# A change to a kernel

A Trainium2 kernel in raw Bass. Each change is traced through the code before it is run; then its result is given, and at the end why.

## The inputs

From the reference program:

~~~python
D_MODEL = 2048
BATCH = 1
SEQ = 512
DEPTH = 1
DEC_BATCH = 8
DEC_SEQ = 4
PAST_LEN = 2048
PAGE_SIZE = 128
A_HEADS = 16
A_HEAD_DIM = 64
A_WIDTH = A_HEADS * A_HEAD_DIM
DECAY_RANK = 64
ICLR_RANK = 64
A_COLS = 4 * A_WIDTH + DECAY_RANK + ICLR_RANK
GN_EPS = 64e-5
B_HEADS = 16
B_KV_HEADS = 4
B_GROUP = B_HEADS // B_KV_HEADS
B_HEAD_DIM = 64
B_WIDTH = B_HEADS * B_HEAD_DIM
B_KV_WIDTH = B_KV_HEADS * B_HEAD_DIM
B_COLS = 2 * B_WIDTH + 6 * B_KV_WIDTH + 3 * B_HEADS
CMP_BLOCK = 32
CMP_STRIDE = 16
SEL_BLOCK = 64
N_SELECT = 16
N_LOCAL = 2
WINDOW = 512
Q_BLOCK = 128
SEL_Q_BLOCK = 16
FORCED_SCORE = 1e4
ATTN_SCALE = B_HEAD_DIM ** -0.5
IN_COLS = A_COLS + B_COLS + 2 * D_MODEL
RMS_EPS = 1e-6
NEG = -1e30
kernel_name = 'hybrid_rwkv7_nsa_step'
~~~

The reference program's inputs, by name, type and shape:

~~~text
x_prompt: float32 [1, 512, 2048]
x_sample: float32 [8, 4, 2048]
cache_cmp_kv: float32 [1, 160, 128, 2, 4, 64]
cache_sel_kv: float32 [1, 160, 128, 2, 4, 64]
cache_win_kv: float32 [1, 8, 512, 2, 4, 64]
state_rwkv: float32 [1, 8, 16, 64, 64]
state_shift: float32 [1, 8, 4224]
page_table: int32 [8, 16]
norm_in: float32 [1, 2048]
w_in: float32 [1, 2048, 11952]
mu_shift: float32 [1, 4224]
w0: float32 [1, 1024]
w_up: float32 [1, 64, 1024]
a0: float32 [1, 1024]
a_up: float32 [1, 64, 1024]
k_k: float32 [1, 1024]
k_a: float32 [1, 1024]
r_k: float32 [1, 16, 64]
gn_w: float32 [1, 1024]
gn_b: float32 [1, 1024]
cmp_pos_k: float32 [1, 32, 64]
cmp_pos_v: float32 [1, 32, 64]
w_cmp_k: float32 [1, 64, 64]
w_cmp_v: float32 [1, 64, 64]
w_pa: float32 [1, 1024, 2048]
w_pb: float32 [1, 1024, 2048]
w_o: float32 [1, 2048, 2048]
norm_out: float32 [2048]
~~~

## The kernel

This version passes the check below. Parts that the changes do not touch are left out, as marked.

~~~python
from contextlib import ExitStack
import numpy as np
import concourse.bass as bass
from concourse import mybir
F32 = mybir.dt.float32
F32R = mybir.dt.float32r
I32 = mybir.dt.int32
ALU = mybir.AluOpType
ACT = mybir.ActivationFunctionType
AX = mybir.AxisListType
P = 128
D_MODEL = 2048
KD = D_MODEL // P
SEQ, DEC_B, DEC_T = 512, 8, 4
NS = DEC_B * DEC_T
NT = SEQ + NS
HALF = NT // 2
# ... lines 18 to 36 left out
    def link(ins):
        count[0] += 1
        ins.then_inc(sem, 1)
        eng.wait_ge(sem, count[0])
        return ins
# ... lines 42 to 44 left out
    link.restart = restart
# ... lines 46 to 62 left out
PIECES = 8
# ... lines 64 to 85 left out
class Projection:
    def __init__(self, nc, A, T, acc):
        sem = nc.alloc_semaphore
        self.nc, self.A, self.T, self.acc = nc, A, T, acc
# ... lines 90 to 100 left out
    def high(self, act, h):
# ... lines 102 to 104 left out
        self.nc.scalar.activation(self.T.Wh[h % N_SPLIT][:, :, :], self.T.raw[h % N_RAW][:, :, :], ACT.Copy)\
# ... lines 106 to 112 left out
    def piece(self, pe, g):
        s, part = divmod(g, PIECES)
# ... lines 115 to 117 left out
        if part == 0 and s >= 2:
            pe.wait_ge(self.evac_done, s - 1)
        hi, lo, acc = T.Wh[h % N_SPLIT], T.Wl[h % N_SPLIT], self.acc[s % 2]
        for k in (2 * part, 2 * part + 1):
            if s == 0:
                pe.wait_ge(self.x_ready, k + 1)
            for m, (w, x) in enumerate(((hi, T.xh), (hi, T.xl), (lo, T.xh))):
                for c in range(2):
                    ins = self.nc.tensor.matmul(acc[:, c, 0:HALF], w[:, k % KH, :], x[:, k, c * HALF:(c + 1) * HALF],
# ... lines 127 to 129 left out
    def evacuate(self, act, s, dst, scale=1.0):
        act.wait_ge(self.half_done, 2 * s + 2)
        self.nc.scalar.activation(dst.rearrange("p (a n) -> p a n", a=2), self.acc[s % 2][:, :, 0:HALF],
                                  ACT.Copy, scale=scale).then_inc(self.evac_done, 1)
# ... lines 134 to 140 left out
LAST_TOKENS = slice(SEQ - 1, NT, 4)
# ... lines 142 to 189 left out
    n, done, out, held, holder, bank = {"act": 0, "dve": 0}, {}, {}, {}, {}, {}
# ... lines 191 to 197 left out
def rwkv(nc, A, T, block):
    place, done_at, out_at, held, bank_of = job_tables()
    with ExitStack() as ctx:
        sb = lambda name, shape: ctx.enter_context(nc.sbuf_tensor(name, shape, F32))
        sem = nc.alloc_semaphore
        bank = ctx.enter_context(nc.psum_tensor("rbank", [P, 4, 512], F32))
# ... lines 204 to 206 left out
        with ExitStack() as early:
            own = lambda name, shape: early.enter_context(nc.sbuf_tensor(name, shape, F32))
            xT = own("xT", [P, KD, NT])
            sq, rs = [own(f"sq{j}", [P, NT]) for j in range(2)], own("rs", [P, NT])
# ... lines 211 to 231 left out
        S, Sd, S_nat = [sb(f"S{j}", [P, P]) for j in range(2)], sb("Sd", [P, P]), sb("S_nat", [P, P])
# ... lines 233 to 241 left out
        squared, ssum, rs_ready, xT_ready = sem("squared"), sem("ssum"), sem("rs_ready"), sem("xT_ready")
# ... lines 243 to 246 left out
        par_ready, scaled, mixed, lora_ready, tanh_done = (
            sem("r_" + n) for n in ("par_ready", "scaled", "mixed", "lora_ready", "tanh_done"))
# ... lines 249 to 293 left out
        def _(pool):
# ... lines 295 to 303 left out
            def send_tail(i, p):
                taken(pool, (i, "tail"))
                of = lambda name, rows: A[name][rows, 0:4 * A_WIDTH].rearrange("a (f p c) -> a f p c", f=4, p=8)[:, :, p, :]
                pool.dma_start(of("p_shift", slice(0, 1)), tail[0:1, :, :]).then_inc(tail_sent, 16)
                pool.dma_start(of("s_shift", slice(0, DEC_B)), tail[1:N_LAST, :, :]).then_inc(tail_sent, 16)
# ... lines 309 to 348 left out
        def _(dve):
# ... lines 350 to 355 left out
            link(v.reciprocal(rs[:, :], rs[:, :]))
# ... lines 357 to 387 left out
            dve.wait_ge(scaled, 1)
            mix(lora_in, lora, lora_mu[:, 0:1], lora_shift).then_inc(lora_ready, 1)
            def mix_pieces(p):
                def one(f):
                    dve.wait_ge(scaled, 1 + 4 * p + f + 1)
# ... lines 393 to 395 left out
            def operand_pieces(i, p):
# ... lines 397 to 413 left out
                def inverse(q):
                    if q == 0:
                        dve.wait_ge(knorm_sqrt, p + 1)
                    link(v.reciprocal(rn[:, q * P:(q + 1) * P], rn[:, q * P:(q + 1) * P]))
# ... lines 418 to 442 left out
            def normal_pieces(i):
                def inverse(q):
                    if q == 0:
                        dve.wait_ge(std_ready, i)
                    cols = slice(q * P, (q + 1) * P)
                    link(v.reciprocal(osd[:, cols], osd[:, cols]))
                def scaled():
# ... lines 450 to 456 left out
                return [*[lambda q=q: inverse(q) for q in range(4)], scaled, shifted, gate_it]
            for i in range(8):
# ... lines 459 to 469 left out
                over = lambda t: t[:, None, :].to_broadcast([P, NCH, CH])
# ... lines 471 to 484 left out
                def g_quarter(q):
                    dve.wait_ge(pe_jobs, done_at[i, f"G{q}"])
                    src = bank[:, bank_of[i, f"G{q}"], :].rearrange("p (n c) -> p n c", c=P)
                    tt(G[:, q % 2, 4 * (q // 2):4 * (q // 2) + 4, :], src,
                       m_G[:, None, :].to_broadcast([P, 4, P]), ALU.mult).then_inc(ev_dve, 1)
# ... lines 490 to 525 left out
                for n in range(NCH):
# ... lines 527 to 541 left out
                    for h, hp in enumerate((slice(0, CH), slice(CH, P))):
# ... lines 543 to 561 left out
        def _(act):
            f = nc.scalar.activation
            two = lambda t: t[:, :].rearrange("p (a n) -> p a n", a=2)
            for k in range(KD):
# ... lines 566 to 569 left out
                f(sq[k % 2][:, :], xT[:, k, :], ACT.Square).then_inc(squared, 1)
            act.wait_ge(ssum, KD)
            act.wait_ge(eps_ready, 1)
            f(two(rs), acc[0][:, :, 0:HALF], ACT.Sqrt, bias=eps[:, 0:1], scale=1.0 / D_MODEL).then_inc(rs_ready, 1)
            W.high(act, 0)
            for k in range(KD):
                act.wait_ge(xT_ready, k + 1)
                f(xh[:, k, :], xT[:, k, :], ACT.Copy).then_inc(xh_ready, 1)
# ... lines 578 to 580 left out
            def evacuate(s):
# ... lines 582 to 596 left out
                W.evacuate(act, s, dst, scale=HD ** -0.5 if c in Q_CHUNKS else 1.0)
# ... lines 598 to 609 left out
            def out(i, name, dst, src=None, func=ACT.Copy, **kw):
# ... lines 611 to 613 left out
            def scale_shift(p, fld):
                if fld == 0:
                    act.wait_ge(W.evac_done, seq_of[24 + p] + 1)
                f(u4[:, fld, :], in4[:, fld, :], ACT.Identity, scale=par2[:, p, fld:fld + 1]).then_inc(scaled, 1)
# ... lines 618 to 621 left out
            def head_zw(i, p):
                act.wait_ge(mixed, 4 * p + 2)
                f(sqk[:, :], u4[:, K_, 0:SEQ], ACT.Square, scale=par[:, p, KK_K:KK_K + 1]).then_inc(sqk_ready, 1)
                b = bank_of[i, "zw"]
                out(i, "zw", two(sw), bank[:, b:b + 2, 0:HALF], ACT.Sigmoid, bias=par[:, p, W0:W0 + 1])
            def head_za(i, p):
                b = bank_of[i, "za"]
                out(i, "za", two(a), bank[:, b:b + 2, 0:HALF], ACT.Sigmoid, bias=par[:, p, A0:A0 + 1])
# ... lines 630 to 633 left out
            def head_exps(i, p):
                act.wait_ge(cum_ready, p + 1)
                act.wait_ge(pe_jobs, done_at[i, "knorm"])
                f(Ei[:, :], cum[:, :], ACT.Exp, scale=-DECAY_SCALE).then_inc(exps_ready, 1)
                f(E0[:, :], E0[:, :], ACT.Exp, scale=DECAY_SCALE).then_inc(exps_ready, 1)
                act.wait_ge(exps_ready, 3 * p + 1)
                f(E1[:, :], cum[:, :], ACT.Exp, scale=DECAY_SCALE).then_inc(exps_ready, 1)
# ... lines 641 to 649 left out
            f(lora[:, :], lora_in[:, :], ACT.Identity, scale=lora_omu[:, 0:1]).then_inc(scaled, 1)
# ... lines 651 to 665 left out
            def squared_rest(i):
                taken(act, (i, "mean"))
                f(osq[:, :], oc[:, :], ACT.Square).then_inc(sq_ready, 1)
# ... lines 669 to 677 left out
            for i in range(8):
# ... lines 679 to 720 left out
                for h, name in enumerate(("W2a", "W2b")):
                    last = f(UV[0:CH, 0, h * CH:(h + 1) * CH], bank[0:CH, bank_of[i, name], 0:CH], ACT.Copy, scale=-1.0)
# ... lines 723 to 743 left out
        def _(pe):
            mm = nc.tensor.matmul
            pe.wait_ge(ones_set, 1)
            for k in range(KD):
                pe.wait_ge(squared, k + 1)
                for h in range(2):
                    ins = mm(acc[0][:, h, 0:HALF], ones[:, :], sq[k % 2][:, h * HALF:(h + 1) * HALF],
# ... lines 751 to 768 left out
            def head(name, i, p):
                job(i, name)
                if name in ("zw", "za"):
                    if name == "zw":
                        pe.wait_ge(wup_in[p % 2], 16 * (p // 2 + 1))
                    rows = slice(0, HD) if name == "zw" else slice(HD, P)
                    for h in range(2):
                        ins = mm(bank[:, bank_of[i, name] + h, 0:HALF], wup[p % 2][rows, :],
                                 lora[rows, h * HALF:(h + 1) * HALF], start=True, stop=True)
# ... lines 778 to 789 left out
            H = (slice(0, CH), slice(CH, P))
# ... lines 791 to 932 left out
def rest(nc, A, T, block):
# ... lines 934 to 937 left out
    with ExitStack() as ctx:
        sb = lambda name, shape: ctx.enter_context(nc.sbuf_tensor(name, shape, F32))
        ps = lambda name, shape: ctx.enter_context(nc.psum_tensor(name, shape, F32))
        sem = nc.alloc_semaphore
# ... lines 942 to 1021 left out
        def _(act):
# ... lines 1023 to 1039 left out
            def copies(s):
                n = s - FIRST
                act.wait_ge(full_tp, n + 1)
                f(u_tail[:, n * P:(n + 1) * P], tps[0:NS, 0:P], ACT.Copy).then_inc(tail_ev, 1)
                if n >= 2:
                    act.wait_ge(tok_out[n % 2], 16 * 2 * (n // 2))
                f(u_tok[n % 2][:, :, :], tpf[n % 2][:, :, :], ACT.Copy).then_inc(full_ev, 1)
            def compressed(b):
                n = place_of[b]
                act.wait_ge(proj_mm, n + 1)
                if b == DEC_B:
                    N = SEQ // STRIDE
                    f(kp_k[:, :, :], ps_c[:, 0:2, 0:N], ACT.Copy)
                    f(kp_v[:, :, :], ps_c[0:N, 2:4, :], ACT.Copy).then_inc(kv_ready, 1)
# ... lines 1054 to 1056 left out
                else:
                    if n:
                        act.wait_ge(kv_sent, 32 * n)
                    f(kv[:, :, :], ps_c[:, :, :], ACT.Copy).then_inc(kv_ready, 1)
# ... lines 1061 to 1082 left out
        def _(dve):
# ... lines 1084 to 1089 left out
            def weighted(s, pos, src, dst):
# ... lines 1091 to 1108 left out
            def sample_step(b, s):
# ... lines 1110 to 1114 left out
                weighted(s, pos_s, X[b % 2][:, :, s, :], lambda half: C[half][:, :].rearrange("p (q x) -> p q x", q=N_PAGES))
# ... lines 1116 to 1123 left out
            def prompt_step(k, s):
# ... lines 1125 to 1128 left out
                weighted(s, pos_w[:, k], src, lambda half: C[half][:, 0:2 * N].rearrange("p (g n) -> p g n", g=2))
# ... lines 1130 to 1144 left out
        def _(pe):
# ... lines 1146 to 1160 left out
            def product(b):
# ... lines 1162 to 1173 left out
                else:
                    pe.wait_ge(pooled_ready, b + 1)
                    x, k, v = pooled[b % 2], slice(0, HD), slice(HD, P)
# ... lines 1177 to 1192 left out
def rwkv_samples(nc, A, ctx):
    sb = lambda name, shape: ctx.enter_context(nc.sbuf_tensor(name, shape, F32))
    sem = nc.alloc_semaphore
    X = sb("sx", [P, DEC_T, 6, HD])
    tab = sb("stab", [P, 5, HD])
    S, prod = (sb(n, [P, HD, HD]) for n in ("sS", "s_prod"))
    w, kraw, sq, kk, b, k2, rk, o, gate = (
        sb("s_" + n, [P, DEC_T, HD]) for n in ("w", "kraw", "sq", "kk", "b", "k2", "rk", "o", "gate"))
# ... lines 1201 to 1205 left out
    o_done, sent, state_in = sem("s_o_done"), sem("s_sent"), sem("s_state_in")
    last_dim = lambda t, i: t[:, i, None, :].to_broadcast([P, HD, HD])
    over_j = lambda t: t[:, :, None].to_broadcast([P, HD, HD])
    over_d = lambda t: t[:, :, None].to_broadcast([P, DEC_T, HD])
    over_t = lambda k: tab[:, None, k, :].to_broadcast([P, DEC_T, HD])
# ... lines 1211 to 1216 left out
    def store(eng):
        eng.wait_ge(stepped, 1)
        eng.dma_start(A["s_rwkv"], S[:, :, :]).then_inc(sent, 16)
        eng.wait_ge(o_done, 1)
        eng.dma_start(A["oS"].rearrange("h n d -> (h n d)").rearrange("(p n) -> p n", p=P),
                      o[:, :, :].rearrange("p t d -> p (t d)")).then_inc(sent, 16)
        eng.wait_ge(sent, 32)
    def act_before(act):
        f = nc.scalar.activation
        act.wait_ge(loaded, 32)
        f(w[:, :, :], sw, ACT.Exp, scale=DECAY_SCALE).then_inc(act_done, 1)
# ... lines 1228 to 1230 left out
    def act_after(act):
        act.wait_ge(var_in, 1)
        nc.scalar.activation(var[:, :], var[:, :], ACT.Sqrt, bias=eps[:, 0:1], scale=1.0 / HD).then_inc(act_done, 1)
    def pool_steps(pool, between):
# ... lines 1235 to 1239 left out
        def link(ins):
            chained(ins)
            between()
        def row_sums(out):
            n = HD // 2
            while n > 1:
                link(tt(prod[:, :, 0:n], prod[:, :, 0:n], prod[:, :, n:2 * n], ALU.add))
                n //= 2
            return tt(out, prod[:, :, 0], prod[:, :, 1], ALU.add)
        for t in range(DEC_T):
            link(tt(prod[:, :, :], S[:, :, :], last_dim(kk, t), ALU.mult))
# ... lines 1251 to 1254 left out
            link(tt(prod[:, :, :], over_j(v[:, t, :]), last_dim(k2, t), ALU.mult))
            link(tt(S[:, :, :], S[:, :, :], prod[:, :, :], ALU.add))
            link(tt(prod[:, :, :], over_j(sa), last_dim(b, t), ALU.mult))
            link(tt(S[:, :, :], S[:, :, :], prod[:, :, :], ALU.subtract))
            link(tt(prod[:, :, :], S[:, :, :], last_dim(X[:, t], 0), ALU.mult))
# ... lines 1260 to 1266 left out
    def dve_before(dve):
        link = same_engine(dve, chain)
# ... lines 1269 to 1271 left out
        link(tt(sq[:, :, :], kraw[:, :, :], kraw[:, :, :], ALU.mult))
        link(red(ss[:, :], sq[:, :, :]))
# ... lines 1274 to 1276 left out
        link(stt(out=k2[:, :, :], in0=k2[:, :, :], scalar=1.0, in1=k, op0=ALU.add, op1=ALU.mult))
        dve.wait_ge(act_done, 2)
        link(vv.reciprocal(ss[:, :], ss[:, :]))
# ... lines 1280 to 1292 left out
    def dve_after(dve):
        link = same_engine(dve, chain)
# ... lines 1295 to 1298 left out
        link(tt(sq[:, :, :], oc[:, :, :], oc[:, :, :], ALU.mult))
        red(var[:, :], sq[:, :, :]).then_inc(var_in, 1)
        dve.wait_ge(act_done, 4)
        link(vv.reciprocal(var[:, :], var[:, :]))
# ... lines 1303 to 1331 left out
    engine = {"C": "dve", "S0": "dve", "S1": "dve", "CT": "act", "T0": "act", "T1": "dve", "O": "dve"}
    place, done, out, bank, held = {}, {}, {}, {}, {}
# ... lines 1334 to 1342 left out
def attend_prompt(nc, A, T, block):
    place, done_at, out_at, bank_of, held = prompt_jobs()
    with ExitStack() as ctx:
        sb = lambda name, shape: ctx.enter_context(nc.sbuf_tensor(name, shape, F32))
        sem = nc.alloc_semaphore
        bank = ctx.enter_context(nc.psum_tensor("a_bank", [P, 4, 512], F32))
# ... lines 1349 to 1356 left out
        S, PT = ([sb(f"a_{n}{j}", [P, 2, SEQ]) for j in range(2)] for n in ("S", "PT"))
# ... lines 1358 to 1360 left out
        part, tiny = [sb(f"a_part{j}", [P, HD]) for j in range(2)], sb("a_tiny", [P, 1])
# ... lines 1362 to 1368 left out
        chain, sent, stored = sem("a_chain"), sem("a_sent"), [sem(f"a_stored{j}") for j in range(2)]
# ... lines 1370 to 1389 left out
        def _(sp):
# ... lines 1391 to 1419 left out
            for w in range(len(ROWS)):
                last = N_TILE * w + N_TILE - 1
                if w % REP == 0 and w:
# ... lines 1423 to 1425 left out
                    sp.dma_start(A["obN"][:, :, g * REP * HD:(g + 1) * REP * HD],
                                 out[g % 2][:, :, :, :].rearrange("p t r d -> p t (r d)")).then_inc(sent, 16)
# ... lines 1428 to 1432 left out
            sp.dma_start(A["obN"][:, :, 3 * REP * HD:], out[1][:, :, :, :].rearrange("p t r d -> p t (r d)")).then_inc(sent, 16)
            store_samples(sp)
            sp.wait_ge(sent, 16 * G_KV)
# ... lines 1436 to 1458 left out
        def _(act):
# ... lines 1460 to 1481 left out
            def exps(u):
                w, t = divmod(u, N_TILE)
                for k in range(2):
                    background(place[f"S{k}", u])
                    taken(act, (f"S{k}", u))
                    f(S[u % 2][:, k, 0:keys(t)], S[u % 2][:, k, 0:keys(t)], ACT.Exp, scale=-1.0,
                      bias=mx[:, u % 4, k:k + 1], accum_out=sums[:, u % 4, k:k + 1]).then_inc(exp_done, 1)
            def row_exps(w):
                background(place["C", w])
                taken(act, ("C", w))
                for t in range(N_TILE):
                    f(Sc[w % 2][:, t, :], Sc[w % 2][:, t, :], ACT.Exp, scale=-1.0, bias=cmx[:, w % 2, t:t + 1],
                      accum_out=csum[:, w % 2, t:t + 1]).then_inc(c_exp, 1)
                act.wait_ge(c_exp, N_TILE * (w + 1))
                f(csum[:, w % 2, :], csum[:, w % 2, :], ACT.Identity, bias=tiny[:, 0:1]).then_inc(csum_ready, 1)
            def row_turned(w):
                background(place["CT", w])
                act.wait_ge(pe_jobs, done_at["CT", w])
                f(PTc[w % 2][:, :, :], bank[:, bank_of["CT", w], 0:P].rearrange("p (t n) -> p t n", t=N_TILE), ACT.Copy)\
# ... lines 1501 to 1516 left out
            for u in range(NU):
# ... lines 1518 to 1524 left out
                f(PT[u % 2][:, 0, 0:keys(t)], bank[:, bank_of["T0", u], 0:keys(t)], ACT.Copy).then_inc(ev_act, 1)
                act.wait_ge(inv_ready, u + 1)
                act.wait_ge(cinv_ready, w + 1)
                f(coef[:, u % 4, 0:1], inv[:, u % 4, 1:2], ACT.Identity, scale=gates[:, t, 32 + w:33 + w])
                f(coef[:, u % 4, 1:2], cinv[:, w % 2, t:t + 1], ACT.Identity, scale=gates[:, t, w:w + 1])\
# ... lines 1530 to 1541 left out
        def _(dve):
            v = nc.vector
            link = same_engine(dve, chain)
            def maxes(u):
                w, t = divmod(u, N_TILE)
                for k in range(2):
                    job = (f"S{k}", u)
                    dve.wait_ge(pe_jobs, done_at[job])
                    v.tensor_tensor_reduce(
                        out=S[u % 2][:, k, 0:keys(t)], in0=bank[:, bank_of[job], 0:keys(t)],
                        in1=bias[w % 2][:, SEQ - keys(t):SEQ], scale=-1.0, scalar=3e38,
                        op0=ALU.add, op1=ALU.min, accum_out=mx[:, u % 4, k:k + 1]).then_inc(ev_dve, 1)
            def row_maxes(w):
                dve.wait_ge(pe_jobs, done_at["C", w])
                for t in range(N_TILE):
                    last = v.tensor_tensor_reduce(
                        out=Sc[w % 2][:, t, :], in0=bank[:, bank_of["C", w], t * N_CMP_PAD:(t + 1) * N_CMP_PAD],
                        in1=cbias[w % 2][:, t, :], scale=-1.0, scalar=LOWEST,
                        op0=ALU.add, op1=ALU.min, accum_out=cmx[:, w % 2, t:t + 1])
                last.then_inc(ev_dve, 1)
            def row_inverse(w):
                dve.wait_ge(csum_ready, w + 1)
                v.reciprocal(cinv[:, w % 2, :], csum[:, w % 2, :]).then_inc(cinv_ready, 1)
            def outs(u):
                w, t = divmod(u, N_TILE)
                g, r = ROWS[w]
                if w % REP == 0 and t == 0 and g >= 2:
                    dve.wait_ge(sent, 16 * (g - 1))
                dve.wait_ge(pe_jobs, done_at["O", u])
                o = lambda k: bank[:, bank_of["O", u], k * HD:(k + 1) * HD]
                link(v.tensor_scalar(part[u % 2][:, :], o(0), inv[:, u % 4, 0:1], gates[:, t, 16 + w:17 + w],
                                     ALU.mult, ALU.mult))
                dve.wait_ge(coef_ready, u + 1)
                link(v.scalar_tensor_tensor(out=part[u % 2][:, :], in0=o(1), scalar=coef[:, u % 4, 0:1],
                                            in1=part[u % 2][:, :], op0=ALU.mult, op1=ALU.add))
                v.scalar_tensor_tensor(out=out[g % 2][:, t, r, :], in0=o(2), scalar=coef[:, u % 4, 1:2],
                                       in1=part[u % 2][:, :], op0=ALU.mult, op1=ALU.add).then_inc(ev_dve, 1)
# ... lines 1579 to 1585 left out
            for u in range(NU):
# ... lines 1587 to 1592 left out
                v.reciprocal(inv[:, u % 4, :], sums[:, u % 4, :]).then_inc(inv_ready, 1)
# ... lines 1594 to 1605 left out
        def _(pe):
# ... lines 1607 to 1632 left out
            def score(u):
                w, t = divmod(u, N_TILE)
                banks = [job(f"S{k}", u) for k in range(2)]
                for k, rows in enumerate((slice(0, HD), slice(HD, P))):
                    done(mm(banks[k][:, 0:keys(t)], q[w % 2][rows, t * P:(t + 1) * P], kT[w // REP % 2][rows, 0:keys(t)],
                            start=True, stop=True))
            def turn(u):
# ... lines 1640 to 1663 left out
            for u in range(NU):
# ... lines 1665 to 1667 left out
                turn(u)
# ... lines 1669 to 1691 left out
    engine = {"sm": "dve", "ptc": "act", "imp": "act", "imp2": "dve", "W": "dve", "K0": "dve", "K1": "dve", "K2": "dve",
              "K3": "dve", "TW": "act", "T0": "dve", "T1": "act", "T2": "act", "T3": "act", "Tn": "act", "Pn": "dve"}
    turning = ("W", "K0", "K1", "K2", "K3", "TW", "Tn", "T0", "T1", "T2", "T3")
    place, done, out, bank, held, last = {}, {}, {}, {}, {}, {}
# ... lines 1696 to 1712 left out
def attend_samples(nc, A, T, block):
    order, place, done_at, out_at, bank_of, held = sample_jobs()
    W = T.W.stage(PROMPT_CHUNKS, N_CHUNK)
    with ExitStack() as ctx:
        sb = lambda name, shape: ctx.enter_context(nc.sbuf_tensor(name, shape, F32))
        sem = nc.alloc_semaphore
        bank = ctx.enter_context(nc.psum_tensor("d_bank", [P, 4, 512], F32))
# ... lines 1720 to 1724 left out
        bias, S = sb("d_bias", [P, S_END]), sb("d_S", [P, S_WNEW])
# ... lines 1726 to 1747 left out
        o_ready, sent, chain = sem("d_o_ready"), sem("d_sent"), sem("d_chain")
# ... lines 1749 to 1818 left out
        def _(act):
# ... lines 1820 to 1845 left out
            def out(job, dst, src):
                background(place[job])
                act.wait_ge(pe_jobs, done_at[job])
                f(dst, src, ACT.Copy).then_inc(ev_act, 1)
            def row_exp(bp):
                taken(act, ("sm", bp))
                f(Sc[:, :], Sc[:, :], ACT.Exp, scale=-1.0, bias=cmn[:, 0:1], accum_out=csum[:, 0:1]).then_inc(c_exp, 1)
# ... lines 1853 to 1862 left out
            def store(bp):
                act.wait_ge(o_ready, bp + 1)
                act.dma_start(A["obS"][bp], o[bp % 2][:, :]).then_inc(sent, 16)
# ... lines 1866 to 1880 left out
            for g2 in range(2):
                rows = slice(g2 * HD, (g2 + 1) * HD)
                for gp in range(2):
                    ins = f(q[rows, :, gp, g2 * 16:(g2 + 1) * 16].rearrange("p b (t r) -> p b t r", r=REP),
                            q_raw[rows, gp, :, :].rearrange("p r (b t) -> p b t r", t=DEC_T), ACT.Copy)
# ... lines 1886 to 1891 left out
            for bp in range(N_BP):
                background(place["W", bp])
                act.wait_ge(w_max, bp + 1)
                f(S[:, S_WIN:S_SEL], S[:, S_WIN:S_SEL], ACT.Exp, scale=-1.0, bias=wmn[:, 2:3], accum_out=sums[:, 5:6])
                f(Sn[bp % 2][:, 0, :], Sn[bp % 2][:, 0, :], ACT.Exp, scale=-1.0, bias=wmn[:, 2:3], accum_out=sums[:, 6:7])\
# ... lines 1897 to 1907 left out
                f(Sn[bp % 2][:, 1, :], Sn[bp % 2][:, 1, :], ACT.Exp, scale=-1.0, bias=smn[:, 0:1], accum_out=sums[:, 4:5])\
                    .then_inc(n_exp, 1)
                for n in range(4):
                    tile = S[:, S_SEL + 512 * n:S_SEL + 512 * (n + 1)]
                    f(tile, tile, ACT.Exp, scale=-1.0, bias=smn[:, 0:1], accum_out=sums[:, n:n + 1]).then_inc(s_exp, 1)
# ... lines 1913 to 1919 left out
            act.wait_ge(sent, 16 * N_BP)
# ... lines 1921 to 1924 left out
        def _(dve):
# ... lines 1926 to 1937 left out
            def lowest(out, a, b, into):
                return ttr(out=out, in0=a, in1=b, scale=-1.0, scalar=3e38, op0=ALU.add, op1=ALU.min, accum_out=into)
# ... lines 1940 to 1944 left out
            def normalize(bp):
                dve.wait_ge(c_exp, bp + 1)
                link(v.reciprocal(csum[:, :], csum[:, :]))
                ts(Sc[:, :], Sc[:, :], csum[:, 0:1], None, ALU.mult).then_inc(c_norm, 1)
            def select(bp):
# ... lines 1950 to 1953 left out
                si = score[:, None, :].to_broadcast([P, N_SEL, N_SEL])
                sj = score[:, :, None].to_broadcast([P, N_SEL, N_SEL])
# ... lines 1956 to 1967 left out
            link(tt(row_gates, bank[:, BANK_A, 0:4 * N_GATE].rearrange("p (x h) -> p x h", h=16),
                    own_head[:, None, :].to_broadcast([P, 12, 16]), ALU.mult))
# ... lines 1970 to 1976 left out
            for bp in range(N_BP):
# ... lines 1978 to 1989 left out
                lowest(tiles, tiles, mb[:, 0:N_SEL - 1, None].to_broadcast([P, N_SEL - 1, SEL_BLOCK]), smn[:, 0:1])
                link(lowest(Sn[bp % 2][:, 1, :], Sn[bp % 2][:, 1, :], mb[:, N_SEL - 1:N_SEL].to_broadcast([P, DEC_T]), smn[:, 1:2]))
# ... lines 1992 to 2002 left out
                link(v.reciprocal(den[:, :], den[:, :]))
# ... lines 2004 to 2011 left out
                if bp >= 2:
                    dve.wait_ge(sent, 16 * (bp - 1))
# ... lines 2014 to 2019 left out
        def _(pe):
# ... lines 2021 to 2026 left out
            rows = lambda b2, gp: slice(b2 * HD + gp * 32, b2 * HD + gp * 32 + 32)
# ... lines 2028 to 2051 left out
            def turn(b, bp, n):
# ... lines 2053 to 2096 left out
            for job in order:
# ... lines 2098 to 2115 left out
                elif name in ("TW", "T0", "T1", "T2", "T3"):
                    ins = turn(b, bp, ("TW", "T0", "T1", "T2", "T3").index(name))
# ... lines 2118 to 2128 left out
KW = A_WIDTH // P
N_OUT = D_MODEL // P
N_HALVES, N_RING_M = 6 * N_OUT, 4
def merge_and_out(nc, A):
    with ExitStack() as ctx:
        sb = lambda name, shape, dt=F32: ctx.enter_context(nc.sbuf_tensor(name, shape, dt))
        sem = nc.alloc_semaphore
# ... lines 2136 to 2139 left out
        prod = sb("m_prod", [P, 2, NT])
        xr, sq = (sb("m_" + n, [P, 2, NT]) for n in ("xr", "sq"))
        oa_s, ob_s = (t[0:NS, :, :].rearrange("p a n -> p (a n)")[:, 0:1024] for t in (xr, sq))
        ident, ones, g_out, eps = sb("m_ident", [P, P]), sb("m_ones", [P, P]), sb("m_g_out", [P, KD]), sb("m_eps", [P, 1])
        own = lambda stack, name, shape, dt: stack.enter_context(nc.sbuf_tensor(name, shape, dt))
        with ExitStack() as place:
            o_hi = own(place, "m_o_hi", [P, KD, NT], F32R)
            with ExitStack() as upper:
                buf = own(upper, "m_buf", [P, KD * NT], F32)
                o_raw = own(upper, "m_o_raw", [P, KD, NT], F32)
                gT = buf[:, 0:KW * NT].rearrange("p (k n) -> p k n", n=NT)
                ob_tok = buf[:, KW * NT:KW * NT + 4096].rearrange("p (t n) -> p t n", t=4)
                sg = o_raw[:, KW:KD, :]
            m_hi, m_lo = (own(place, "m_m_" + n, [P, KD, NT], F32R) for n in ("hi", "lo"))
        h = own(ctx, "m_h", [P, KD, NT], F32)
        acc = [ctx.enter_context(nc.psum_tensor(f"m_acc{j}", [P, 2, 512], F32)) for j in range(2)]
        turn = [ctx.enter_context(nc.psum_tensor(f"m_turn{j}", [P, 512], F32)) for j in range(2)]
        sum_sq = ctx.enter_context(nc.psum_tensor("m_sum_sq", [P, 2, 512], F32))
        oa_in, ob_in, g_in = ([sem(f"m_{n}{q}") for q in range(2)] for n in ("oa_in", "ob_in", "g_in"))
        oa_s_in, ob_s_in, ident_in, g_out_in = (sem("m_" + n) for n in ("oa_s_in", "ob_s_in", "ident_in", "g_out_in"))
        w_in, gates_in = ([sem(f"m_{n}{j}") for j in range(N_RING_M)] for n in ("w_in", "gates_in"))
        x_in = [sem(f"m_x_in{j}") for j in range(2)]
        w_hi_done, w_lo_done, half_done, gated = (sem("m_" + n) for n in ("w_hi_done", "w_lo_done", "half_done", "gated"))
        sig, silu, tps, taken, o_hi_done, o_lo_done = (
            sem("m_" + n) for n in ("sig", "silu", "tps", "taken", "o_hi_done", "o_lo_done"))
        multiplied, m_sum, m_hi_done, m_lo_done = (sem("m_" + n) for n in ("multiplied", "m_sum", "m_hi_done", "m_lo_done"))
# ... lines 2166 to 2171 stand in the diff
        SCALE_AT = 2 * N_OUT + 20
        first_half = lambda n: n if n < 2 * N_OUT else 2 * n - 2 * N_OUT
        last_half = lambda n: first_half(n + 1) - 1
        AHEAD = 2
        TURN_AT = 3
        def halves_of(n):
            first = 0 if n == 0 else first_half(n) + AHEAD
            return range(first, min(first_half(n + 1) + AHEAD, N_HALVES))
        def turns_of(n):
            return (2 * (n - TURN_AT), 2 * (n - TURN_AT) + 1) if 0 <= n - TURN_AT < 4 else ()
        @block.sync
        def _(sp):
            def weights(x):
                if x < 2 * N_OUT:
                    src = A["w_mo"][x % N_OUT][:, x // N_OUT * KW:(x // N_OUT + 1) * KW, :]
                else:
                    u, k = divmod(x - 2 * N_OUT, 2)
                    src = A["w_mo"][N_OUT + u % N_OUT][:, k * KW:(k + 1) * KW, :]
# ... lines 2190 to 2193 left out
            def residual(u):
                t, c = divmod(u, N_OUT)
                sp.dma_start(xr[:, u % 2, 0:HALF], A["xT"][:, c, t * HALF:(t + 1) * HALF]).then_inc(x_in[u % 2], 16)
# ... lines 2197 to 2205 left out
                sp.dma_start(ob_tok[:, :, 512 * q:512 * (q + 1)], A["obN"][:, :, 512 * q:512 * (q + 1)]).then_inc(ob_in[q], 16)
            for n in range(2, N_RING_M):
                merge_gates(n)
            residuals = [0]
            for x in range(N_RING_M, N_HALVES):
                sp.wait_ge(w_lo_done, x - N_RING_M + 1)
                weights(x)
                if x < 2 * N_OUT:
                    sp.wait_ge(multiplied, x - N_RING_M + 1)
                    merge_gates(x)
                elif x >= 2 * N_OUT + N_RING_M and x % 2 and residuals[0] < 2 * N_OUT:
                    c = residuals[0]
                    if c < 2:
                        sp.wait_ge(taken, 2 + KW)
                    else:
                        sp.wait_ge(added, c - 1)
                    residual(c)
                    residuals[0] += 1
# ... lines 2224 to 2229 stand in the diff
                src = A["obS"][b // 2, (b % 2) * HD:(b % 2 + 1) * HD, :].rearrange("(g t r) d -> t g (r d)", g=G_KV, t=DEC_T)
                pool.dma_start(ob_s[b * DEC_T:(b + 1) * DEC_T, :].rearrange("n (g x) -> n g x", g=G_KV), src)\
                    .then_inc(ob_s_in, 16)
            for q in range(2):
                rows = slice(COL_GB + 512 * q, COL_GB + 512 * (q + 1))
# ... lines 2235 to 2246 stand in the diff
            act.dma_start(oa_s[:, :].rearrange("n (h d) -> n h d", h=16), A["oS"].rearrange("h n d -> n h d"))\
                .then_inc(oa_s_in, 16)
            act.dma_start(ident[:, :], A["ident"]).then_inc(ident_in, 16)
            def high_part(x):
                act.wait_ge(w_in[x % N_RING_M], 16 * (x // N_RING_M + 1))
                if x >= N_RING_M:
                    act.wait_ge(half_done, x - N_RING_M + 1)
                f(w_hi[x % N_RING_M][:, :, :], w[x % N_RING_M][:, :, :], ACT.Copy).then_inc(w_hi_done, 1)
            def sigmoid(n):
                act.wait_ge(gates_in[n % N_RING_M], 16 * (n // N_RING_M + 1))
                f(gates[n % N_RING_M][:, :], gates[n % N_RING_M][:, :], ACT.Sigmoid).then_inc(gated, 1)
            def o_high(k):
                cols = slice(0, SEQ if k < KW else NT)
                f(o_hi[:, k, cols], o_raw[:, k, cols], ACT.Copy).then_inc(o_hi_done, 1)
            def square(u):
                t, c = divmod(u, N_OUT)
# ... lines 2263 to 2269 stand in the diff
                f(prod[:, 0, t * HALF:(t + 1) * HALF], sum_sq[:, t, 0:HALF], ACT.Sqrt, bias=eps[:, 0:1], scale=1.0 / D_MODEL)\
                    .then_inc(rooted, 1)
            for k in range(KW):
                if k % 4 == 0:
                    act.wait_ge(oa_in[k // 4], 16)
                if k in (0, 3, 5):
                    high_part((k + 1) // 2 - (k > 0))
                o_high(k)
            act.wait_ge(taken, 1)
            f(o_hi[:, 0:KW, SEQ:NT], o_raw[:, 0:KW, SEQ:NT], ACT.Copy).then_inc(o_hi_done, 1)
            for n in range(UNITS):
                for x in halves_of(n):
                    if n or x > 2:
                        high_part(x)
                if n < 2 * N_OUT:
                    sigmoid(n)
                if 1 <= n < 3:
                    q = n - 1
                    act.wait_ge(g_in[q], 16)
                    f(sg[:, 4 * q:4 * q + 4, :], gT[:, 4 * q:4 * q + 4, :], ACT.Sigmoid).then_inc(sig, 1)
                for c in turns_of(n):
                    act.wait_ge(taken, 2 + c + 1)
                    o_high(KW + c)
                if N_OUT < n <= 2 * N_OUT:
                    c = n - 1 - N_OUT
                    act.wait_ge(m_sum, c + 1)
                    f(m_hi[:, c, :], prod[:, c % 2, :], ACT.Copy).then_inc(m_hi_done, 1)
                if n > 2 * N_OUT:
                    square(n - 1 - 2 * N_OUT)
                if n == SCALE_AT - 1:
# ... lines 2300 to 2305 stand in the diff
            link = same_engine(dve, chain)
            link(v.memset(eps[:, :], RMS_EPS))
            def low_part(x):
                dve.wait_ge(w_hi_done, x + 1)
                if x >= N_RING_M:
                    dve.wait_ge(half_done, x - N_RING_M + 1)
                j = x % N_RING_M
                v.tensor_tensor(w_lo[j][:, :, :], w[j][:, :, :], w_hi[j][:, :, :].bitcast(F32), ALU.subtract)\
                    .then_inc(w_lo_done, 1)
            def o_low(k):
                dve.wait_ge(o_hi_done, k + 1 if k < KW else k + 2)
                cols = slice(0, SEQ if k < KW else NT)
                v.tensor_tensor(o_lo[:, k, cols], o_raw[:, k, cols], o_hi[:, k, cols].bitcast(F32), ALU.subtract)\
                    .then_inc(o_lo_done, 1)
            def silu_half(q):
                dve.wait_ge(sig, q + 1)
                half = slice(4 * q, 4 * q + 4)
                v.tensor_tensor(gT[:, half, :], gT[:, half, :], sg[:, half, :], ALU.mult).then_inc(silu, 1)
            def gate_product(n):
                dve.wait_ge(half_done, last_half(n) + 1)
                dve.wait_ge(gated, n + 1)
                dst = o_raw[:, n, :] if n < N_OUT else prod[:, n % 2, :]
                v.tensor_tensor(two(dst), acc[n % 2][:, :, 0:HALF], two(gates[n % N_RING_M][:, :]), ALU.mult).then_inc(multiplied, 1)
            def merged(n):
                c = n - N_OUT
                if c >= 2:
                    dve.wait_ge(m_lo_done, c - 1)
                gate_product(n)
                dve.wait_ge(multiplied, n + 1)
                v.tensor_tensor(prod[:, n % 2, :], prod[:, n % 2, :], o_raw[:, c, :], ALU.add).then_inc(m_sum, 1)
            def merged_low(c):
                dve.wait_ge(m_hi_done, c + 1)
                v.tensor_tensor(m_lo[:, c, :], prod[:, c % 2, :], m_hi[:, c, :].bitcast(F32), ALU.subtract).then_inc(m_lo_done, 1)
            def add_residual(n):
                u = n - 2 * N_OUT
                t, c = divmod(u, N_OUT)
                dve.wait_ge(half_done, last_half(n) + 1)
                dve.wait_ge(x_in[u % 2], 16 * (u // 2 + 1))
# ... lines 2344 to 2357 stand in the diff
                elif n < 2 * N_OUT:
                    merged(n)
                else:
                    add_residual(n)
            for k in range(KW):
                if k in (0, 3, 5):
                    low_part((k + 1) // 2 - (k > 0))
                o_low(k)
            dve.wait_ge(tps, 1)
            v.tensor_copy(o_raw[:, 0:KW, SEQ:NT], turn[0][:, 0:KW * NS].rearrange("p (k n) -> p k n", n=NS)).then_inc(taken, 1)
            dve.wait_ge(o_hi_done, KW + 1)
            v.tensor_tensor(o_lo[:, 0:KW, SEQ:NT], o_raw[:, 0:KW, SEQ:NT], o_hi[:, 0:KW, SEQ:NT].bitcast(F32), ALU.subtract)\
                .then_inc(o_lo_done, 1)
            for n in range(UNITS):
                for x in halves_of(n):
                    if n or x > 2:
                        low_part(x)
                if 1 <= n < 3:
                    silu_half(n - 1)
                if n == TURN_AT:
                    dve.wait_ge(silu, 2)
                    dve.wait_ge(tps, 2)
                    v.tensor_tensor(o_raw[:, KW:KD, SEQ:NT], turn[1][:, 0:KW * NS].rearrange("p (k n) -> p k n", n=NS),
                                    gT[:, :, SEQ:NT], ALU.mult).then_inc(taken, 1)
                for c in turns_of(n):
                    dve.wait_ge(tps, 2 + c + 1)
                    v.tensor_tensor(o_raw[:, KW + c, 0:SEQ], turn[c % 2][:, :], gT[:, c, 0:SEQ], ALU.mult).then_inc(taken, 1)
                if n:
                    finish(n - 1)
                for c in turns_of(n):
                    o_low(KW + c)
                if N_OUT + 2 <= n <= 2 * N_OUT:
                    merged_low(n - 2 - N_OUT)
# ... lines 2391 to 2405 stand in the diff
            def turn_samples(j, src):
                for c in range(KW):
                    ins = mm(turn[j][:, c * NS:(c + 1) * NS], src[:, c * P:(c + 1) * P], ident[0:NS, 0:NS], start=True, stop=True)
                ins.then_inc(tps, 1)
            def turn_prompt(c):
                pe.wait_ge(ob_in[c // 4], 16)
                pe.wait_ge(taken, 1 if c == 0 else 2 if c == 1 else c + 1)
                for t in range(4):
                    ins = nc.tensor.transpose(turn[c % 2][:, t * P:(t + 1) * P], ob_tok[:, t, c * P:(c + 1) * P], ident[:, :])
                ins.then_inc(tps, 1)
            def half(x, out, tiles, x_hi, x_lo, start, stop, ready, parts=(0, 1)):
                pe.wait_ge(w_lo_done, x + 1)
                j = x % N_RING_M
                for k in tiles:
                    if ready is not None:
                        pe.wait_ge(ready[0], k + 1 + ready[1])
                    for m, (a, b) in enumerate(((w_hi, x_hi), (w_hi, x_lo), (w_lo, x_hi))):
                        for c in parts:
                            ins = mm(out[:, c, 0:HALF], a[j][:, k % KW, :], b[:, k, c * HALF:(c + 1) * HALF],
                                     start=(start and k == tiles[0] and m == 0), stop=(stop and k == tiles[-1] and m == 2))
                ins.then_inc(half_done, 1)
            def square_sum(u):
                pe.wait_ge(squared, u + 1)
                t, c = divmod(u, N_OUT)
                mm(sum_sq[:, t, 0:HALF], ones[:, :], sq[:, u % 2, 0:HALF], start=(c == 0), stop=(c == N_OUT - 1))\
                    .then_inc(summed, 1)
            lower, upper = range(KW), range(KW, KD)
            def first_unit():
                pe.wait_ge(w_lo_done, 1)
                for c in range(2):
# ... lines 2436 to 2440 left out
                    for k in lower:
                        if c == 0:
                            pe.wait_ge(o_lo_done, k + 1)
                        for m, (a, b) in enumerate(((w_hi, o_hi), (w_hi, o_lo), (w_lo, o_hi))):
                            ins = mm(acc[0][:, c, 0:HALF], a[0][:, k, :], b[:, k, c * HALF:(c + 1) * HALF],
# ... lines 2446 to 2476 left out
        before = nc.snapshot_sems()
# ... lines 2478 to 2484 left out
def laid_out(i):
# ... lines 2486 to 2491 left out
    out = {
# ... lines 2493 to 2524 left out
        "g_out": per_channel(i["norm_out"][0] if i["norm_out"].ndim > 1 else i["norm_out"]),
# ... lines 2526 to 2581 left out
_OUTS = [
    ("yT", (P, KD, NT)),
# ... lines 2584 to 2595 left out
def kernel(**inputs):
# ... lines 2597 to 2601 left out
    A = {}
    for name, a in arrays.items():
        arrays[name] = a = np.ascontiguousarray(a)
        A[name] = nc.dram_tensor(f"in_{name}", a.shape, mybir.dt.from_np(a.dtype), kind="ExternalInput").ap()
    for name, shape in _OUTS:
        A[name] = nc.dram_tensor(f"out_{name}", shape, F32, kind="ExternalOutput").ap()
    for name, shape in _SCRATCH:
        A[name] = nc.dram_tensor(f"tmp_{name}", shape, F32, kind="Internal").ap()
# ... lines 2610 to 2613 left out
    y = out["yT"].transpose(2, 1, 0).reshape(NT, D_MODEL)
    out["y_prompt"], out["y_sample"] = y[:SEQ], y[SEQ:]
    return tuple(out[n].reshape(s) for n, s in zip(_RESULTS, _SHAPES))
~~~

## The check

Each version is built for the chip and then run in the instruction-level simulator with its race detector on. The run must end, and the outputs must be finite and agree with the reference within bounds. A version can fail by a data race, a semaphore race, a deadlock, NaN or inf, wrong values, a read of memory that it has not written, or a refusal by the build. The simulator fills memory that was never written with NaN and refuses most reads of bytes that still belong to an earlier tile. The race detector takes semaphore waits and drains, with what follows from them, as order. Queue order serves between TensorE's matmuls and transposes, except in the row-tile case below; on another engine it does not order a compute instruction's write after an earlier compute instruction's read, whatever the distance. It also counts as data races, when nothing orders them, two engines on one PSUM bank and 32-partition quadrant, reads included; two matmuls from different row tiles of one tiling mode into one bank and quadrant; and two Pool instructions in which different Q7 cores both read or both write the same 16 partitions, the cores being counted from each operand's start partition. A wait on an engine's compute instruction covers its earlier compute instructions. Most reads of SBUF or PSUM bytes last written under another tensor's name are refused, padding included.

## Change 1, to the kernel above

~~~diff
--- before.py
+++ after.py
@@ -2166,6 +2166,10 @@
         added, squared, summed, rooted, scaled, sent = (
             sem("m_" + n) for n in ("added", "squared", "summed", "rooted", "scaled", "sent"))
         chain, ones_set = sem("m_chain"), sem("m_ones_set")
+        weighted, inverted, inv_copied, group_done, last_out = (
+            sem("m_" + n) for n in ("weighted", "inverted", "inv_copied", "group_done", "last_out"))
+        N_GROUP, OWN_GROUP = 4, 3
+        group = lambda t, q: h[:, N_GROUP * q:N_GROUP * (q + 1), t * HALF:(t + 1) * HALF]
         block = ctx.enter_context(nc.Block(no_gpsimd_drain=True))
         two = lambda t: t.rearrange("p (a n) -> p a n", a=2)
         UNITS = 4 * N_OUT
@@ -2224,6 +2228,10 @@
             for c in range(residuals[0], 2 * N_OUT):
                 sp.wait_ge(added, c - 1)
                 residual(c)
+            for q in range(OWN_GROUP):
+                sp.wait_ge(group_done, q + 1)
+                sp.dma_start(A["yT"][:, N_GROUP * q:N_GROUP * (q + 1), HALF:NT], group(1, q)).then_inc(last_out, 16)
+            sp.wait_ge(last_out, 16 * OWN_GROUP)
         @block.gpsimd
         def _(pool):
             for b in range(DEC_B):
@@ -2235,12 +2243,16 @@
                 pool.dma_start(gT[:, 4 * q:4 * q + 4, :], A["uT"][rows, :].rearrange("(c p) n -> p c n", p=P)).then_inc(g_in[q], 16)
             pool.dma_start(g_out[:, :], A["g_out"]).then_inc(g_out_in, 16)
             nc.gpsimd.memset(ones[:, :], 1.0).then_inc(ones_set, 1)
-            for t in range(2):
-                cols = slice(t * HALF, (t + 1) * HALF)
-                for q in range(4):
-                    pool.wait_ge(scaled, N_OUT * t + 4 * q + 4)
-                    pool.dma_start(A["yT"][:, 4 * q:4 * q + 4, cols], h[:, 4 * q:4 * q + 4, cols]).then_inc(sent, 16)
-            pool.wait_ge(sent, 128)
+            for q in range(4):
+                pool.wait_ge(scaled, 4 * q + 4)
+                pool.dma_start(A["yT"][:, 4 * q:4 * q + 4, 0:HALF], group(0, q)).then_inc(sent, 16)
+            pool.wait_ge(weighted, 2 * N_OUT)
+            pool.wait_ge(inv_copied, 1)
+            nc.gpsimd.tensor_tensor(group(1, OWN_GROUP), group(1, OWN_GROUP),
+                                    prod[:, 1, None, HALF:NT].to_broadcast([P, N_GROUP, HALF]), ALU.mult).then_inc(scaled, 1)
+            pool.wait_ge(scaled, N_OUT + 1)
+            pool.dma_start(A["yT"][:, N_GROUP * OWN_GROUP:, HALF:NT], group(1, OWN_GROUP)).then_inc(sent, 16)
+            pool.wait_ge(sent, 80)
         @block.scalar
         def _(act):
             f = nc.scalar.activation
@@ -2263,7 +2275,12 @@
                 act.wait_ge(added, u + 1)
                 if u >= 2:
                     act.wait_ge(summed, u - 1)
-                f(sq[:, u % 2, 0:HALF], h[:, c, t * HALF:(t + 1) * HALF], ACT.Square).then_inc(squared, 1)
+                part = h[:, c, t * HALF:(t + 1) * HALF]
+                f(sq[:, u % 2, 0:HALF], part, ACT.Square).then_inc(squared, 1)
+                if u == 0:
+                    act.wait_ge(g_out_in, 16)
+                act.wait_ge(squared, u + 1)
+                f(part, part, ACT.Identity, scale=g_out[:, c:c + 1]).then_inc(weighted, 1)
             def root(t):
                 act.wait_ge(summed, N_OUT * (t + 1))
                 act.wait_ge(m_lo_done, N_OUT)
@@ -2300,6 +2317,8 @@
                     root(0)
             square(2 * N_OUT - 1)
             root(1)
+            act.wait_ge(inverted, 2)
+            f(prod[:, 1, HALF:NT], turn[1][:, 0:HALF], ACT.Copy).then_inc(inv_copied, 1)
         @block.vector
         def _(dve):
             v = nc.vector
@@ -2344,14 +2363,12 @@
                 v.tensor_tensor(h[:, c, t * HALF:(t + 1) * HALF], acc[n % 2][:, t, 0:HALF], xr[:, u % 2, 0:HALF], ALU.add)\
                     .then_inc(added, 1)
             def inverse(t):
-                cols = slice(t * HALF, (t + 1) * HALF)
                 dve.wait_ge(rooted, t + 1)
-                link(v.reciprocal(prod[:, 1, cols], prod[:, 0, cols]))
-                dve.wait_ge(squared, N_OUT * (t + 1))
-            def scale(t, k):
-                cols = slice(t * HALF, (t + 1) * HALF)
-                v.scalar_tensor_tensor(out=h[:, k, cols], in0=h[:, k, cols], scalar=g_out[:, k:k + 1], in1=prod[:, 1, cols],
-                                       op0=ALU.mult, op1=ALU.mult).then_inc(scaled, 1)
+                v.reciprocal(turn[t][:, 0:HALF], prod[:, 0, t * HALF:(t + 1) * HALF]).then_inc(inverted, 1)
+                dve.wait_ge(inverted, t + 1)
+                dve.wait_ge(weighted, N_OUT * (t + 1))
+            def scale(k):
+                v.tensor_tensor(h[:, k, 0:HALF], h[:, k, 0:HALF], turn[0][:, 0:HALF], ALU.mult).then_inc(scaled, 1)
             def finish(n):
                 if n < N_OUT:
                     gate_product(n)
@@ -2391,15 +2408,15 @@
                 if n == 2 * N_OUT:
                     merged_low(N_OUT - 1)
                 if n == SCALE_AT:
-                    dve.wait_ge(g_out_in, 16)
                     inverse(0)
                 if SCALE_AT <= n < SCALE_AT + N_OUT // 2:
                     for k in range(2):
-                        scale(0, 2 * (n - SCALE_AT) + k)
+                        scale(2 * (n - SCALE_AT) + k)
             finish(UNITS - 1)
             inverse(1)
-            for k in range(N_OUT):
-                scale(1, k)
+            for q in range(OWN_GROUP):
+                v.tensor_tensor(group(1, q), group(1, q), turn[1][:, None, 0:HALF].to_broadcast([P, N_GROUP, HALF]), ALU.mult)\
+                    .then_inc(group_done, 1)
         @block.tensor
         def _(pe):
             mm = nc.tensor.matmul
~~~

### Trace

1. The hunks, in order.
- New semaphores `weighted`, `inverted`, `inv_copied`, `group_done`, `last_out`; `group(t, q)` is `h[:, 4q:4q+4, t*HALF:(t+1)*HALF]`, with HALF = 544 // 2 = 272.
- SP stores `group(1, 0..2)` on `group_done` and counts `last_out`.
- Pool stores half 0 on `scaled`, multiplies `group(1, 3)` by `prod[:, 1, HALF:NT]`, stores it and waits `sent` 80.
- ACT `square` scales `part` in place by `g_out`, increments `weighted` and takes over the `g_out_in` wait.
- ACT ends with a copy of `turn[1]` into `prod[:, 1, HALF:NT]` (`inv_copied`).
- DVE `inverse` writes PSUM `turn[t]`; `scale(k)` reads `turn[0]`.
- DVE tail: the `g_out_in` wait goes, and three group multiplies read `turn[1]`.

2. Constants. N_OUT = 16, UNITS = 64, SCALE_AT = 52. `square(u)` runs at n = 33..63 for u = 0..30, then `square(31)`, so `squared` and `weighted` end at 32. `scale(k)` runs at n = 52..59 for k = 0..15, which gives `scaled` = 16. `root(0)` runs at n = 51.

3. ACT in-place scaling. Does the Identity overwrite `part` before Square has read it? `act.wait_ge(squared, u + 1)` stands between them, and only `square` increments this `squared`. The write of `part` by DVE `add_residual` is covered by `act.wait_ge(added, u + 1)`. PE `square_sum` reads `sq`, not `h`, so the sum of squares is unscaled, as before. `g_out` is read first at u = 0, just after `act.wait_ge(g_out_in, 16)`. DVE no longer reads `g_out`, so its dropped wait protected nothing that remains.

4. Values. Old: h·g·(1/rms). New: ACT applies g[c] to all 32 (t, c) parts, then `turn[t]` supplies 1/rms. Half 0 is covered by k = 0..15. Half 1 is covered by DVE chunks 0..11 and Pool chunks 12..15. Each part is scaled once by each factor.

5. Operand legality. `reciprocal` writes fp32 to `turn[t][:, 0:272]`, within 512 columns, and VectorE may write 4-byte types to PSUM. `scale` and the group multiply each have one PSUM input; the Trainium skill, PSUM page, allows VectorE at most one tensor input from PSUM. Pool's multiply uses `h` and `prod`, both SBUF, all starting at partition 0, so each Q7 core keeps its own 16 partitions. It follows `pool.wait_ge(weighted, 32)`, far behind the `ones` memset.

6. `turn[0]` at n = 52. Are the earlier users done? PE's last writes are `turn_prompt(6)` into `turn[0]` and `turn_prompt(7)` into `turn[1]`; DVE waited `tps` up to `2 + 7 + 1` = 10 at n = 6. DVE's own reads of `turn` incremented `taken`. ACT waited `taken` ≥ 10 before `o_high(15)`, and `rooted` comes later on ACT. `dve.wait_ge(rooted, 1)` covers ACT's earlier instructions, so the old reads precede the new write. No ACT or PE access to `turn[0]` is printed after n = 6.

7. `scale(k)` inputs. `dve.wait_ge(inverted, 1)` orders the read of `turn[0]` after the reciprocal. `dve.wait_ge(weighted, 16)` orders it after ACT's scaling of u = 0..15, issued by n = 48. Pool waits `scaled` 4, 8, 12, 16, met by DVE alone, since Pool's own increment comes after those waits. The 17th increment is Pool's, issued after `scaled` ≥ 16, so `pool.wait_ge(scaled, N_OUT + 1)` has a single source. Four stores plus one give `sent` = 5·16 = 80, which matches the constant.

8. Deadlock? ACT at n = 51 waits `summed` ≥ 16, as before. ACT's new waits are on its own `squared`, on a Pool load issued early, and on `inverted` 2. `inverted` 2 needs `rooted` 2, which ACT issues just before. DVE's `weighted` 32 comes from `square(31)`, ahead of `root(1)`. SP waits `group_done` 1..3 and then `last_out` = 48, the total of three stores. Every wait can be met.

9. `prod[:, 1, HALF:NT]`. The last earlier reader is `merged_low(15)`. `root` holds `act.wait_ge(m_lo_done, N_OUT)`, so ACT's copy follows it. Pool reads the bytes after `inv_copied` ≥ 1, under the same name `prod`. Pool's `group(1, 3)` is ready by `weighted` ≥ 32, and its store waits `scaled` 17. DVE's groups 0..2 touch other chunks of `h`, and the `yT` regions are disjoint.

10. `turn[1]` in the tail. The DVE sequence is:
`v.reciprocal(turn[1][:, 0:HALF], ...).then_inc(inverted, 1)`, `dve.wait_ge(inverted, 2)`, `dve.wait_ge(weighted, 32)`, then three `tensor_tensor` reads of `turn[1][:, None, 0:HALF]`.
The ACT sequence is:
`act.wait_ge(inverted, 2)`, then `f(prod[:, 1, HALF:NT], turn[1][:, 0:HALF], ACT.Copy).then_inc(inv_copied, 1)`.
Both readers are ordered after the write. `turn[1]` is [128, 512] fp32, 2 KiB per partition, one bank, and both read columns 0:272 on all four quadrants.

11. Is either reader ordered against the other? DVE's last waits are `rooted` 2, `inverted` 2 and `weighted` 32. `weighted` 32 is the Identity in `square(31)` and `rooted` 2 is `root(1)`; both precede the copy on ACT, so neither covers it. The only wait on `inv_copied` is `pool.wait_ge(inv_copied, 1)`. ACT has no wait on `group_done`; only SP waits on it. The DVE tail and ACT's last lines are printed whole in the diff. By the time `inverted` reaches 2, `weighted` is already 32, so both engines are released by the same increment and start on the bank together.

12. Does read against read count? The check counts two engines on one PSUM bank and quadrant as a data race, reads included. The Trainium skill, PSUM page, reports that a ScalarE read with a VectorE read on one bank and quadrant raises `PSUM_COLLISION` and returns wrong data. The ACT copy and DVE's q = 0 multiply are such a pair, and so are q = 1 and q = 2.

13. Remaining places. The removed `dve.wait_ge(squared, ...)` is replaced by `weighted`, which follows each Square. The removed `link` is replaced by the `inverted` wait. Five more semaphores are allocated; the running total sits in lines left out. No SBUF or PSUM tensor is added.

14. Weighing. Operands are legal, counts agree, no wait cycle appears and the arithmetic is kept. One fault stands: ACT's copy from `turn[1]` and DVE's group multiplies read the same PSUM bank with no semaphore path either way. The missing order does not depend on the schedule, and the two are released together by `inverted` = 2. The forecast is a PSUM bank conflict reported as a data race near the end of the kernel.

Verdict before the run: it fails with a data race (chance of passing: 5 in 100).

### Result

The version failed with a data race.

~~~text
PsumBankConflict: PSUM bank conflict (core 0): DVE READ(m_turn1) and the earlier Activation READ(m_turn1) both use PSUM bank 5, partitions 0-31, and nothing orders them: the earlier instruction is Activation instruction #1577 and engine DVE is only synchronized with Activation instructions through #1576.
Prior Instruction I-30404 : ACT Activation wait:S[m_inverted]>=2 out=[dt.float32@m_prod_set+816:[[1088, 128], [1, 272]]] in=[dt.float32@m_turn1_set:[[512, 128], [1, 272]], 0, 1, 0] func=ActivationFunctionType.Copy  update:S[m_inv_copied]++1
Current Instruction I-31046 : DVE TensorTensor wait:S[m_weighted]>=32 out=[dt.float32@m_h_set+272:[[8704, 128], [544, 4], [1, 272]]] in=[dt.float32@m_h_set+272:[[8704, 128], [544, 4], [1, 272]], dt.float32@m_turn1_set:[[512, 128], [0, 4], [1, 272]]] op=AluOpType.mult  update:S[m_group_done]++1
~~~

## Trying a fix

Step 11 found this fault. The message's Prior Instruction, Activation #1577, is the `inv_copied` copy reading `m_turn1`; the Current Instruction is the first DVE group multiply, whose `m_weighted` >= 32 reaches only #1576. Both use bank 5. DVE must wait for `inv_copied` before its three multiplies; `turn[0]` has no second reader.

~~~diff
--- before.py
+++ after.py
@@ -2415,4 +2415,5 @@
             finish(UNITS - 1)
             inverse(1)
+            dve.wait_ge(inv_copied, 1)
             for q in range(OWN_GROUP):
                 v.tensor_tensor(group(1, q), group(1, q), turn[1][:, None, 0:HALF].to_broadcast([P, N_GROUP, HALF]), ALU.mult)\
~~~

The wait puts all three DVE reads of `turn[1]` after ACT's copy, the only other engine's access in the tail. The copy needs only `inverted` 2, which DVE's reciprocal raises before the new wait, so no cycle forms. `inv_copied` has one increment and may be waited on by both Pool and DVE. No count or space changes. What remains is a second fault hidden behind the first, in the Pool group multiply or its store, where the trace found none. Chance of passing: 93 in 100.

The patched version passed the check.

The run confirms that the added wait orders the copy and the group multiplies; the patched version was not run on a chip. The patch cures the fault. It gives up only DVE starting its tail multiplies beside ACT's copy. Pool's share stays, and no other place needs mending. One number is tied to the wrong wait: "whose `m_weighted` >= 32 reaches only #1576". That count ends at the Identity in `square(31)`; `rooted` 2 reaches `root(1)`, #1576. The try's "the only other engine's access in the tail" rests also on PE lines that are left out; the pass bears it out.

## Why change 1 failed

The rule comes from the check: two engines on one bank and quadrant need an order, reads included. The Trainium skill, PSUM page, agrees: an overlapping ScalarE read and VectorE read raise `PSUM_COLLISION` and mostly return wrong data, so a chip can be harmed too where the two reads overlap in time (not run on a chip).

The kernel before the change kept the reciprocal in SBUF, `prod[:, 1, cols]`, so no bank was shared there.

The trace in hindsight. The forecast was right. Steps 10 to 12 decided it, and they hold.

Step 6's "No ACT or PE access to `turn[0]` is printed after n = 6" leaves open the PE lines left out, and step 13's semaphore total sits in lines left out too. The patched version keeps `inverse`, `scale`, the five semaphores and Pool's multiply, so the checker accepts those parts. The q = 1 and q = 2 pairs of step 12 are not named in the message; the same wait orders them.

To carry over. When a change moves a value from SBUF into a PSUM tile, list every engine that reads or writes that bank, by 32-partition quadrant. Two readers of one bank and quadrant on different engines that wait on the same producer increment are ordered after the write, but that wait does not order them against each other. They need an order by semaphores, direct or through other instructions, or a single engine.
